# A change to a kernel

A Trainium2 kernel in raw Bass. Each change is traced through the code before it is run; then its result is given, and at the end why.

## The inputs

From the reference program:

~~~python
D_MODEL = 1024
BATCH = 1
SEQ = 256
DEPTH = 1
N_HEADS = 16
N_KV_GROUPS = 4
HEADS_PER_GROUP = N_HEADS // N_KV_GROUPS
D_QK = 96
D_V = 64
CMP_BLOCK = 32
CMP_STRIDE = 16
CMP_HIDDEN = 256
SLC_BLOCK = 64
SLC_TOPN = 16
SLC_QUERY_BLOCK = 64
WINDOW = 512
WIN_QUERY_BLOCK = 128
ATTN_SCALE = D_QK ** -0.5
FORCE_BONUS = 1e6
N_BUCKETS = 32
MAX_DISTANCE = 128
CONV_CHANNELS = D_MODEL
CONV_WIDTH = 31
PEER_HEADS = 8
PEER_NKEYS = 128
PEER_EXPERTS = PEER_NKEYS * PEER_NKEYS
PEER_DQ = 256
PEER_TOPK = 16
PEER_TOKEN_BLOCK = 128
Q_COLS = N_HEADS * D_QK
K_COLS = N_KV_GROUPS * D_QK
V_COLS = N_KV_GROUPS * D_V
NSA_GATE_COLS = 3 * N_HEADS
GLU_COLS = 2 * CONV_CHANNELS
MERGE_COLS = 2 * D_MODEL
IN_SPLITS = (Q_COLS, K_COLS, K_COLS, K_COLS, V_COLS, V_COLS, V_COLS, NSA_GATE_COLS, GLU_COLS, MERGE_COLS)
IN_COLS = sum(IN_SPLITS)
NORM_EPS = 1e-6
NEG_INF = -1e30
kernel_name = 'hybrid_nsa_conformer_peer_block'
~~~

The reference program's inputs, by name, type and shape:

~~~text
x: float32 [1, 256, 1024]
c: float32 [1, 1024]
w_ada: float32 [1, 1024, 6144]
b_ada: float32 [1, 6144]
g_pre_mix: float32 [1, 1024]
g_post_mix: float32 [1, 1024]
g_pre_ffn: float32 [1, 1024]
g_post_ffn: float32 [1, 1024]
rel_table: float32 [32, 16]
w_in: float32 [1, 1024, 7600]
cmp_w1k: float32 [1, 3072, 256]
cmp_w2k: float32 [1, 256, 96]
cmp_pos_k: float32 [1, 32, 96]
cmp_w1v: float32 [1, 2048, 256]
cmp_w2v: float32 [1, 256, 64]
cmp_pos_v: float32 [1, 32, 64]
w_attn_out: float32 [1, 1024, 1024]
conv_w: float32 [1, 31, 1, 1024]
conv_b: float32 [1, 1024]
conv_ln_g: float32 [1, 1024]
conv_ln_b: float32 [1, 1024]
w_conv_out: float32 [1, 1024, 1024]
w_out: float32 [1, 1024, 1024]
peer_wq: float32 [1, 1024, 2048]
peer_subkeys: float32 [1, 8, 2, 128, 128]
peer_u: float32 [1, 16384, 1024]
peer_v: float32 [1, 16384, 1024]
~~~

## The kernel

This version passes the check below. Parts that the changes do not touch are left out, as marked.

~~~python
from contextlib import ExitStack
import numpy as np
# ... lines 3 to 8 stand in the diff
ACT = mybir.ActivationFunctionType
AX = mybir.AxisListType.X
P = 128
D = 1024
DT = D // P
SEQ = 256
TT = SEQ // P
HEADS = 16
GROUPS = 4
REP = HEADS // GROUPS
DQK = 96
DV = 64
CMP_L = 32
CMP_ST = 16
NCMP = SEQ // CMP_ST - 1
HID = 256
SCALE = DQK ** -0.5
BUCKETS = 32
MAXDIST = 128
TAPS = 31
PADT = TAPS - 1
PH = 8
NK = 128
TOPK = 16
NE = PH * TOPK
REV = 2 * SEQ - 1
# ... lines 35 to 47 stand in the diff
    def add(self, ins):
        ins.then_inc(self.sem, 1)
        self.k += 1
        return self.n + self.k
    def link(self, ins):
        self.eng.wait_ge(self.sem, self.add(ins))
    def enter(self, i, per):
        self.base, self.per = self.n + self.k, per
        self.n, self.k = self.base + i * per, 0
    def leave(self, times):
        assert self.k == self.per, self.k
        self.n, self.k = self.base + self.per * times, 0
def build(nc, a, out):
    ctx = ExitStack()
    with ctx:
        def sb(name, shape, dt=F32):
            return ctx.enter_context(nc.sbuf_tensor(name, shape, dt))
        def sem(name):
            return ctx.enter_context(nc.semaphore(name))
        arena = sb("arena", [P, 16, D])
        ring = arena[:, 0:RING, :]
        front = arena[:, 4:8, :].rearrange("p a b -> p (a b)")
# ... lines 70 to 82 stand in the diff
        subk = kT_[:, 0:2 * PH * NK].rearrange("p (m k) -> p m k", k=NK)
        V = sb("V", [P, TT, 2 * GROUPS * DV])
        gates = sb("gates", [P, TT, 3, HEADS])
        upad = upad_.rearrange("p (j t) -> p j t", j=DT)
        y = sb("y", [P, DT, SEQ])
        yf = y[:, :, :].rearrange("p a b -> p (a b)")
        swork = yf[:, 0:512].rearrange("p (m k) -> p m k", k=NK)
        cand = yf[:, 512:1024].rearrange("p (h c) -> p h c", h=2)
        cwork = yf[:, 1024:1536].rearrange("p (h c) -> p h c", h=2)
# ... lines 92 to 101 stand in the diff
        cact = sc[:, 3072:4096]
# ... lines 103 to 115 stand in the diff
        cols = sb("cols", [P, NCOLS])
        mod = sb("mod", [P, 48])
        modst = sb("modst", [P, 8])
        A1 = sb("A1", [P, DT])
# ... lines 120 to 144 left out
        rstd = sb("rstd", [P, 8])
# ... lines 146 to 164 left out
        pb = ctx.enter_context(nc.psum_tensor("pb", [P, 8, 512], F32))
        s_x, s_c, s_cols, s_tbl, s_oh, s_small = (sem(n) for n in
                                                  ("x_in", "c_in", "cols_in", "table_in", "onehot_in", "small_in"))
        ring_in = [sem(f"ring_in{i}") for i in range(RING)]
        ada_in1 = [sem(f"ada_in1_{i}") for i in range(8)]
        ada_in = [sem(f"ada_in{i}") for i in range(8)]
# ... lines 171 to 176 stand in the diff
            sem(n) for n in ("a_evac", "a_v", "a_hk", "a_kc", "a_hv", "a_vc", "a_stdc", "a_z"))
        a_cexp, a_exp, a_pt, a_pct, a_at, a_row, a_h2T, a_q, a_wexp = (
            sem(n) for n in ("a_cexp", "a_exp", "a_pt", "a_pct", "a_at", "a_row", "a_h2T", "a_q", "a_wexp"))
        a_s = sem("a_s")
        a_turn, a_gl, a_dg = sem("a_turn"), sem("a_gl"), sem("a_dg")
        p_rev, p_cmpb, p_xT, p_mean, p_var, p_hk, p_kc, p_hv, p_vc = (
            sem(n) for n in ("p_rev", "p_cmpb", "p_xT", "p_mean", "p_var", "p_hk", "p_kc",
                             "p_hv", "p_vc"))
        p_cs, p_s, p_t, p_ct, p_o, p_at, p_ao, p_row, p_out, p_h2T, p_q, p_sc = (
            sem(n) for n in ("p_cs", "p_s", "p_t", "p_ct", "p_o", "p_at", "p_ao", "p_row", "p_out", "p_h2T",
                             "p_q", "p_sc"))
        v_chain, v_xs, v_hT, v_y, v_vec, v_pos, v_yc, v_sq, v_yn, v_zb = (
            sem(n) for n in ("v_chain", "v_xs", "v_hT", "v_y", "v_vec", "v_pos", "v_yc", "v_sq", "v_yn", "v_zb"))
        v_cs, v_csub, v_st, v_mx, v_coef, v_o, v_at, v_m, v_row, v_x2, v_h2 = (
            sem(n) for n in ("v_cs", "v_csub", "v_st", "v_mx", "v_coef", "v_o", "v_at", "v_m", "v_row", "v_x2",
                             "v_h2"))
        v_idx, v_wsub, v_cf, v_out = sem("v_idx"), sem("v_wsub"), sem("v_cf"), sem("v_out")
        u_in = [sem(f"u_in{i}") for i in range(CH)]
        v_in = [sem(f"v_in{i}") for i in range(CH)]
        u_free, v_free, g_staged, g_turn = sem("u_free"), sem("v_free"), sem("g_staged"), sem("g_turn")
        o_done = sem("o_done")
        rev_dram = nc.dram_tensor("rev_scratch", (HEADS, P, REV), F32).ap()
        def unit_keys(n):
            tt, h = divmod(n, HEADS)
            return tt, h, h // REP, h % REP, P * (tt + 1)
        NU = TT * HEADS
        block = ctx.enter_context(nc.Block())
        @block.sync
# ... lines 205 to 218 stand in the diff
            sp.dma_start(posk[:, :], a["pos_k"]).then_inc(s_small, 16)
# ... lines 220 to 226 stand in the diff
            for t in range(TT):
                sp.wait_ge(v_out, t + 1)
                sp.dma_start(out[t * P:(t + 1) * P, :], x[:, t, :]).then_inc(o_done, 16)
            sp.wait_ge(o_done, 16 * TT)
        @block.gpsimd
        def _(g):
# ... lines 233 to 235 left out
            nc.gpsimd.memset(ones[:, :], 1.0 / D).then_inc(g_const, 1)
            g_ch.link(nc.gpsimd.memset(ident[:, :], 0.0))
            nc.gpsimd.affine_select(out=ident[:, :], in_=ident[:, :], compare_op=ALU.not_equal, fill=1.0, base=0,
                                    pattern=[[-1, P]], channel_multiplier=1).then_inc(g_const, 1)
            nc.gpsimd.iota(iota16[:, :], pattern=[[1, TOPK]], base=0, channel_multiplier=0,
                           allow_small_or_imprecise_dtypes=True).then_inc(g_const, 1)
# ... lines 242 to 265 stand in the diff
                g.sem_inc(g_turn, 1)
                for b in range(SEG):
                    c = k * SEG + b
                    nc.gpsimd.tensor_copy(stage[:, b, :], idx[:, c, :]).then_inc(g_staged, 1)
                    g.wait_ge(g_staged, c + 1)
                    g.sem_inc(g_turn, 1)
                    for s in range(CH):
                        g.wait_ge(u_free, c * CH + (s + 1))
                        g.sem_inc(g_turn, 1)
# ... lines 275 to 278 left out
                    for s in range(CH):
                        g.wait_ge(v_free, c * CH + (s + 1))
                        g.sem_inc(g_turn, 1)
# ... lines 282 to 286 left out
        def _(pe):
            mm = nc.tensor.matmul
            pe.sem_inc(v_free, CH // 2)
            pe.wait_ge(g_const, 4)
            pe.wait_ge(v_xs, TT)
            for j in range(DT):
                for t in range(TT):
                    o = (j % 2) * SEQ + t * P
# ... lines 295 to 317 stand in the diff
            for t in range(TT):
                for n in range(NCMP):
# ... lines 320 to 334 stand in the diff
                last = mm(pb[:, 4, 0:SEQ], ones[:, :], y[:, k, :], start=(k == 0), stop=(k == DT - 1))
            last.then_inc(p_mean, 1)
            def hidden(bank, dk, A, B):
                for hh in range(2):
                    for l in range(CMP_L):
                        src, o = (A, l) if l < CMP_ST else (B, l)
# ... lines 341 to 347 left out
            hidden(5, DQK, kcA, kcB).then_inc(p_hk, 1)
# ... lines 349 to 359 left out
            hidden(7, DV, vcA, vcB).then_inc(p_hv, 1)
            pe.wait_ge(a_hv, 1)
            for g in range(GROUPS):
                for k in range(2):
# ... lines 364 to 376 stand in the diff
            pe.wait_ge(a_stdc, 1)
            def cmp_scores(gi):
                tt, g = divmod(gi, GROUPS)
# ... lines 380 to 392 left out
            def scores(n):
                tt, h, g, hh, keys = unit_keys(n)
                if n >= 2:
                    pe.wait_ge(v_st, n - 1)
# ... lines 397 to 409 left out
            def values(n):
# ... lines 411 to 417 left out
                bank = 6 + hh // 2
# ... lines 419 to 438 left out
            pe.wait_ge(v_at, 2 * GROUPS * TT)
            pe.wait_ge(a_pt, NU)
            pe.wait_ge(a_pct, GROUPS * TT)
            for t in range(TT):
                for jj in range(2):
                    for j in range(4):
                        last = nc.tensor.transpose(pb[:, 2 + 2 * t + jj, j * P:(j + 1) * P],
# ... lines 446 to 459 stand in the diff
                for j in range(DT):
# ... lines 461 to 474 stand in the diff
                for t in range(TT):
                    o = (j % 2) * SEQ + t * P
# ... lines 477 to 496 stand in the diff
            pe.sem_inc(v_free, CH // 2)
            def expert_chunk(t, b, c, first=False):
                for s in range(CH):
# ... lines 500 to 512 left out
        def _(act):
            fn = nc.scalar.activation
            def turn():
                act.sem_inc(a_turn, 1)
            act.wait_ge(s_c, 16)
            fn(cact, cact, ACT.Silu).then_inc(a_c, 1)
            act.wait_ge(s_x, 16)
            for t in range(TT):
                fn(xs[:, t, :], x[:, t, :], ACT.Square, accum_out=ss[:, t:t + 1]).then_inc(a_ss, 1)
            act.wait_ge(a_ss, TT)
            act.wait_ge(g_const, 4)
            fn(std[:, 0:TT], ss[:, 0:TT], ACT.Sqrt, scale=1.0 / D, bias=eps[:, :]).then_inc(a_std, 1)
            def evac(tile, s, dst, func, rows_=P):
# ... lines 526 to 538 stand in the diff
            for t in range(TT):
                o = t * NCMP * HEADS
# ... lines 541 to 560 stand in the diff
            act.wait_ge(p_kc, 1)
            fn(kcT[:, :], pb[0:DQK, 6, 0:GROUPS * NCMP], ACT.Copy).then_inc(a_kc, 1)
            act.wait_ge(p_var, 1)
            fn(stdc[:, :], pb[:, 4, SEQ:2 * SEQ], ACT.Sqrt, bias=eps[:, :]).then_inc(a_stdc, 1)
            act.wait_ge(v_yn, 1)
# ... lines 566 to 576 stand in the diff
                act.wait_ge(v_mx, n + 1)
                if gi >= 2 and hh == 0:
                    act.wait_ge(v_coef, gi - 1)
                for b in range(2):
                    fn(S[:, n % 2, b, 0:keys], S[:, n % 2, b, 0:keys], ACT.Exp, bias=nm[:, n % 2, b:b + 1],
                       accum_out=Z[:, gi % 2, hh, 1 + b:2 + b]).then_inc(a_exp, 1)
            for n in range(NU + 1):
                gi = n // REP
                if n < NU:
                    if n % REP == 0:
                        act.wait_ge(v_csub, gi + 1)
                        fn(Sc[:, :, :], Sc[:, :, :], ACT.Exp).then_inc(a_cexp, 1)
                    exps(n)
                if n >= 1:
# ... lines 591 to 595 left out
                    fn(PT[:, u % 2, 0:2 * P * (tt + 1)], pb[:, 2 + u % 2, 0:2 * P * (tt + 1)],
                       ACT.Copy).then_inc(a_pt, 1)
                if n < NU and n % REP == 1:
                    act.wait_ge(p_ct, gi + 1)
                    if gi >= 1:
                        act.wait_ge(p_o, gi * REP)
                    fn(PcT[0:NCMP, :], pb[0:NCMP, 5, :], ACT.Copy).then_inc(a_pct, 1)
# ... lines 603 to 621 stand in the diff
                act.wait_ge(a_ss, 2 * TT + t + 1)
# ... lines 623 to 634 stand in the diff
                       ACT.Copy).then_inc(a_s, 1)
            def unit_exp(k):
                act.wait_ge(v_wsub, k + 1)
                fn(wgt[:, SEG * k:SEG * (k + 1), :], wgt[:, SEG * k:SEG * (k + 1), :], ACT.Exp).then_inc(a_wexp, 1)
            unit_exp(0)
            for k in range(UNITS):
                if k + 1 < UNITS:
                    unit_exp(k + 1)
                with act.Fori(0, SEG // 2) as i:
                    for b in range(2):
                        c = i * 2 + (SEG * k + b)
                        act.wait_ge(u_free, c * CH + 2 * CH)
                        fn(gl[:, b, :], dot[:, b, :], ACT.Gelu_apprx_tanh).then_inc(a_gl, 1)
                        act.wait_ge(v_cf, c + 1)
                        for s in range(CH):
                            fn(diag[:, b, s, :], ident[:, :], ACT.Copy, scale=cf[:, b, s:s + 1]).then_inc(a_dg, 1)
            for t in range(TT):
# ... lines 652 to 655 left out
                fn(std[:, 6 + t:7 + t], ss[:, 6 + t:7 + t], ACT.Sqrt, scale=1.0 / D, bias=eps[:, :]).then_inc(a_std, 1)
        @block.vector
        def _(dve):
            V_ = nc.vector
            ch = Chain(dve, v_chain)
            dve.sem_inc(u_free, CH)
            def ada_part(i, landed, n, w=adaw):
                for s in range(8):
                    dve.wait_ge(landed[s], n * 16 + 16)
                    V_.tensor_tensor_reduce(out=w[:, s, :], in0=w[:, s, :], in1=cact, scale=1.0, scalar=0.0,
                                            op0=ALU.mult, op1=ALU.add, accum_out=modst[:, s:s + 1]
                                            ).then_inc(ada_used, 1)
                dve.wait_ge(ada_used, i * 8 + 8)
# ... lines 669 to 690 stand in the diff
                    last = V_.tensor_tensor(u, u, y[:, r * 4 + jj, :], ALU.mult)
                    n = ch.add(last)
                dve.wait_ge(v_chain, n)
                for k in range(TAPS):
                    for jj in range(4):
# ... lines 696 to 700 left out
                        else:
                            dve.wait_ge(v_chain, n - 3 + (jj if k == TAPS - 1 else 0))
                            ins = V_.scalar_tensor_tensor(out=y[:, j, :], in0=upad[:, j, k:k + SEQ], scalar=w,
                                                          in1=y[:, j, :], op0=ALU.mult, op1=ALU.add)
                        if k < TAPS - 1:
                            n = ch.add(ins)
# ... lines 707 to 717 stand in the diff
            ch.add(V_.tensor_copy(vec4[:, 2, :], mod[:, 24:32]))
            ch.link(V_.tensor_tensor(vec4[:, 3, :], mod[:, 40:48], cols[:, C_GOF:C_GOF + DT], ALU.mult))
            dve.wait_ge(a_evac, T_V)
            dve.wait_ge(s_small, 64)
            dve.wait_ge(v_hT, DT)
            for dst, src, pos, dk, o in ((kcA, kT[0:DQK, :, 0, :], posk, DQK, 0), (kcB, kT[0:DQK, :, 0, :], posk, DQK, CMP_ST),
                                         (vcA, vcT[0:DV, :, :], posv, DV, 0), (vcB, vcT[0:DV, :, :], posv, DV, CMP_ST)):
                V_.tensor_tensor(
# ... lines 726 to 728 left out
                    ALU.add).then_inc(v_pos, 1)
            dve.wait_ge(p_mean, 1)
            ch.link(V_.tensor_tensor(y[:, :, :], y[:, :, :],
                                     pb[:, 4, 0:SEQ].unsqueeze(1).broadcast_to((P, DT, SEQ)), ALU.subtract))
            V_.tensor_tensor(upad[:, :, 0:SEQ], y[:, :, :], y[:, :, :], ALU.mult).then_inc(v_sq, 1)
            dve.wait_ge(a_stdc, 1)
            ch.link(V_.reciprocal(stdc[:, :], stdc[:, :]))
# ... lines 736 to 742 stand in the diff
                dve.wait_ge(ring_used, T_CO + j + 1)
                V_.tensor_tensor(upad[:, j, 0:SEQ], pb[:, j % 4, 0:SEQ], sig[:, DT + j, :], ALU.mult).then_inc(v_zb, 1)
            dve.wait_ge(tb_in, 16)
            dve.wait_ge(a_cmpb, 1)
            dve.wait_ge(p_vc, 1)
            def cmp_logits(gi):
# ... lines 749 to 752 left out
                V_.scalar_tensor_tensor(out=Sc[:, :, :],
                                        in0=pb[:, 4, 0:REP * NCMP].rearrange("p (h n) -> p h n", h=REP),
                                        scalar=SCALE, in1=tbc[:, tt, g * REP:(g + 1) * REP, :],
                                        op0=ALU.mult, op1=ALU.add).then_inc(v_cs, 1)
                dve.wait_ge(v_cs, gi + 1)
                ch.link(V_.tensor_reduce(nmc[:, :], Sc[:, :, :], AX, ALU.max))
                V_.tensor_tensor(Sc[:, :, :], Sc[:, :, :], nmc[:, :].unsqueeze(2).broadcast_to((P, REP, NCMP)),
                                 ALU.subtract).then_inc(v_csub, 1)
# ... lines 761 to 772 left out
            def combine(gi):
# ... lines 774 to 786 left out
                for pr in range(2):
                    dve.wait_ge(v_o, 2 * gi + pr + 1)
                    o = (g * REP + 2 * pr) * DV
                    V_.tensor_reduce(attn[:, tt, o:o + 2 * DV].rearrange("p (h d) -> p h d", d=DV),
                                     otmp[:, pr, :].rearrange("p (h b d) -> p h d b", h=2, b=3),
                                     AX, ALU.add).then_inc(v_at, 1)
# ... lines 793 to 804 left out
            wide_bank = (0, 1, 6, 7)
            def row(v):
                if v:
                    dve.wait_ge(p_row, v)
# ... lines 809 to 814 stand in the diff
                dve.wait_ge(ring_used, T_AO + j + 1)
# ... lines 816 to 839 stand in the diff
                dve.wait_ge(v_chain, n)
                for m in range(n_rows):
                    ch.add(V_.max_index(idxs(m)[:, 0:8], vals(m)[:, 0:8], src(m)))
                    n = ch.add(V_.match_replace(work(m), vals(m)[:, 0:8], src(m), -3.0e38))
# ... lines 844 to 892 left out
            for k in range(UNITS):
# ... lines 894 to 897 left out
                with dve.Fori(0, SEG // 2) as i:
                    for b in range(2):
                        c = i * 2 + (SEG * k + b)
                        for s in range(CH):
                            dve.wait_ge(u_in[s], c * 16 + 16)
                            V_.tensor_tensor_reduce(out=urow[:, s, :], in0=urow[:, s, :], in1=h2[:, t, :], scale=1.0,
                                                    scalar=0.0, op0=ALU.mult, op1=ALU.add,
                                                    accum_out=dot[:, b, s:s + 1]).then_inc(u_free, 1)
                        dve.wait_ge(a_gl, c + 1)
                        V_.tensor_tensor(cf[:, b, :], gl[:, b, :], wgt[:, c, :], ALU.mult).then_inc(v_cf, 1)
            for t in range(TT):
# ... lines 909 to 915 stand in the diff
def bucket(dist):
    exact = BUCKETS // 2
    nf = np.maximum(dist, 1).astype(np.float32)
    big = exact + (np.log(nf / np.float32(exact)) / np.float32(np.log(MAXDIST / exact)) * np.float32(BUCKETS - exact)).astype(np.int32)
    b = np.where(dist < exact, dist, np.minimum(big, BUCKETS - 1))
# ... lines 921 to 981 left out
~~~

## The check

Each version is built for the chip and then run in the instruction-level simulator with its race detector on. The run must end, and the outputs must be finite and agree with the reference within bounds. A version can fail by a data race, a semaphore race, a deadlock, NaN or inf, wrong values, a read of memory that it has not written, or a refusal by the build. The simulator fills memory that was never written with NaN and refuses most reads of bytes that still belong to an earlier tile.

## Change 1, to the kernel above

~~~diff
--- before.py
+++ after.py
@@ -3,6 +3,7 @@
 import concourse.bass as bass
 from concourse import mybir
 F32 = mybir.dt.float32
+F32R = mybir.dt.float32r
 I32 = mybir.dt.int32
 U32 = mybir.dt.uint32
 ALU = mybir.AluOpType
@@ -35,13 +36,17 @@
 EPS = 1e-6
 NEG = -1e30
 RING = 4
+SPLITS = 2
+ROUND = 8
 CH = 8
 CPT = NE // CH
 SEG = 4
 UNITS = TT * CPT // SEG
 T_GLU, T_MERGE, T_GROUP, T_V, T_CO, T_AO, T_OUT, T_WQ, TILES = 0, 16, 32, 64, 72, 80, 88, 96, 112
+T_PLAIN = T_WQ + 4
 C_BADA, C_GPM, C_GOM, C_GPF, C_GOF, C_CB, C_LG, C_LB, C_CW = 0, 48, 56, 64, 72, 80, 88, 96, 104
 NCOLS = C_CW + TAPS * DT
+VHALF = (2 * GROUPS * DV + 3 * HEADS) // 2
 class Chain:
     def __init__(self, eng, sem):
         self.eng, self.sem, self.n, self.k = eng, sem, 0, 0
@@ -70,13 +75,16 @@
         upad_ = front[:, 0:DT * (PADT + SEQ)]
         vcT = front[:, DT * (PADT + SEQ):DT * (PADT + SEQ) + GROUPS * SEQ].rearrange("p (g t) -> p g t", g=GROUPS)
         adaw = arena[:, 8:16, :]
-        adaw1 = arena[:, 0:8, :]
+        adaw0 = arena[:, 0:8, :]
         w1 = arena[:, 8:16, :].rearrange("p a b -> p (a b)").rearrange("p (l n) -> p l n", n=HID)
         urow = arena[:, 8:16, :]
         def vrow(s):
             return arena[:, (s + 4) % CH, :]
         x = sb("x", [P, TT, D])
-        hT = sb("hT", [P, DT, SEQ])
+        whi = sb("whi", [P, SPLITS, D], F32R)
+        wlo = sb("wlo", [P, SPLITS, D], F32R)
+        xhi = sb("xhi", [P, DT, SEQ], F32R)
+        xlo = sb("xlo", [P, DT, SEQ], F32R)
         qT = sb("qT", [P, HEADS, SEQ])
         kT_ = sb("kT", [P, GROUPS * 3 * SEQ])
         kT = kT_[:, :].rearrange("p (g b t) -> p g b t", g=GROUPS, b=3)
@@ -92,10 +100,12 @@
         oneh = yf[:, 1536:2048].rearrange("p (e c) -> p e c", c=TOPK)
         sig = sb("sig", [P, 2 * DT, SEQ])
         h2 = sig[:, 0:8, :].rearrange("p a b -> p (a b)").rearrange("p (t d) -> p t d", t=TT)
-        tb = sb("tb", [P, HEADS, SEQ])
-        tbf = tb[:, :, :].rearrange("p a b -> p (a b)")
-        ohc = tbf[0:BUCKETS + 1, 0:NCMP * SEQ].rearrange("p (n t) -> p n t", n=NCMP)
-        rows = tbf.rearrange("p (v d) -> p v d", v=4)
+        tb = arena[:, 8:12, :].rearrange("p a b -> p (a b)").rearrange("p (h t) -> p h t", h=HEADS)
+        qf = qT[:, :, :].rearrange("p a b -> p (a b)")
+        ohc = qf[0:BUCKETS + 1, 0:NCMP * SEQ].rearrange("p (n t) -> p n t", n=NCMP)
+        rows = [qf[:, v * D:(v + 1) * D] for v in range(3)] + [V[:, :, :].rearrange("p a b -> p (a b)")]
+        query = qT[:, 0:4, :]
+        h2T = qT[:, 4:12, :]
         sc = sb("sc", [P, 4096])
         xs = sc[:, 0:2048].rearrange("p (t d) -> p t d", t=TT)
         ohr = sc[0:BUCKETS + 1, 2048:2560]
@@ -103,13 +113,12 @@
         kcA, kcB, vcA, vcB = (sc[:, 1024 * i:1024 * i + 1024].rearrange("p (g t) -> p g t", g=GROUPS)
                               for i in range(4))
         attn = xs
-        attnT = sc[:, 2048:4096].rearrange("p (j t) -> p j t", j=DT)
         ssb = sc[:, :].rearrange("p (t m k) -> p t m k", t=TT, k=NK)
         S_ = sb("S", [P, 2 * 2 * SEQ])
         S = S_[:, :].rearrange("p (u b t) -> p u b t", u=2, b=2)
         revsb = S_[0:HEADS, 0:512]
         wide = S_[:, :].rearrange("p (j t) -> p j t", j=DT)
-        junk = S_[:, :]
+        junk = sc[:, 0:1024]
         PT = sb("PT", [P, 2, 512])
         tmp = PT[:, :, :].rearrange("p a b -> p (a b)")
         PcT = sb("PcT", [P, 512])
@@ -171,6 +180,7 @@
         ada_more = [sem(f"ada_more{i}") for i in range(8)]
         rev_out, tb_in, w1_in, sub_in = sem("rev_out"), sem("tb_in"), sem("w1_in"), sem("sub_in")
         ring_used, ada_used = sem("ring_used"), sem("ada_used")
+        w_hi, w_lo, x_hi, x_lo = sem("w_hi"), sem("w_lo"), sem("x_hi"), sem("x_lo")
         g_const, g_rowok, g_chain = sem("g_const"), sem("g_rowok"), sem("g_chain")
         a_c, a_ss, a_std, a_rev, a_cmpb = (sem(n) for n in ("a_c", "a_ss", "a_std", "a_rev", "a_cmpb"))
         a_evac, a_v, a_hk, a_kc, a_hv, a_vc, a_stdc, a_z = (
@@ -205,14 +215,14 @@
         def _(sp):
             sp.dma_start(cact, a["c"].partition_broadcast(P)).then_inc(s_c, 16)
             for s in range(8):
-                sp.dma_start(adaw[:, s, :], a["w_ada"][s]).then_inc(ada_in[s], 16)
+                sp.dma_start(adaw0[:, s, :], a["w_ada"][s]).then_inc(ada_in[s], 16)
             sp.dma_start(cols[:, :], a["cols"]).then_inc(s_cols, 16)
             sp.dma_start(x[:, :, :], a["x"].rearrange("(t p) d -> p t d", p=P)).then_inc(s_x, 16)
             for s in range(8):
-                sp.dma_start(adaw1[:, s, :], a["w_ada"][8 + s]).then_inc(ada_in1[s], 16)
+                sp.dma_start(adaw[:, s, :], a["w_ada"][8 + s]).then_inc(ada_in1[s], 16)
             sp.dma_start(table[0:BUCKETS, :], a["rel_table"]).then_inc(s_tbl, 16)
             for s in range(RING):
-                sp.wait_ge(ada_used, 8 + s + 1)
+                sp.wait_ge(ada_used, s + 1)
                 sp.dma_start(ring[:, s, :], a["w_stream"][s]).then_inc(ring_in[s], 16)
             sp.dma_start(ohr, a["onehot_rev"]).then_inc(s_oh, 16)
             sp.dma_start(ohc, a["onehot_cmp"]).then_inc(s_oh, 16)
@@ -220,7 +230,11 @@
             sp.dma_start(posv[:, :], a["pos_v"]).then_inc(s_small, 16)
             sp.dma_start(w2k[:, :, :], a["w2k"]).then_inc(s_small, 16)
             sp.dma_start(w2v[:, :, :], a["w2v"]).then_inc(s_small, 16)
-            with sp.Fori(1, TILES // RING) as r:
+            with sp.Fori(1, T_PLAIN // RING + 1) as r:
+                for s in range(RING):
+                    sp.wait_ge(w_lo, (r - 1) * RING + s + 1)
+                    sp.dma_start(ring[:, s, :], a["w_stream"][r * RING + s]).then_inc(ring_in[s], 16)
+            with sp.Fori(T_PLAIN // RING + 1, TILES // RING) as r:
                 for s in range(RING):
                     sp.wait_ge(ring_used, (r - 1) * RING + s + 1)
                     sp.dma_start(ring[:, s, :], a["w_stream"][r * RING + s]).then_inc(ring_in[s], 16)
@@ -242,24 +256,59 @@
             g_ch.link(nc.gpsimd.memset(rowok[:, :], 1.0))
             nc.gpsimd.affine_select(out=rowok[:, :], in_=rowok[:, :], compare_op=ALU.is_ge, fill=0.0,
                                     base=-(CMP_L - 1), pattern=[[0, 1]], channel_multiplier=1).then_inc(g_rowok, 1)
+            def split_lo(slot, tile):
+                g.wait_ge(w_hi, tile + 1)
+                g.sem_inc(g_turn, 1)
+                nc.gpsimd.tensor_tensor(wlo[:, slot % SPLITS, :], ring[:, slot % RING, :],
+                                        whi[:, slot % SPLITS, :].bitcast(F32), ALU.subtract).then_inc(w_lo, 1)
+            def ada_load(i):
+                for s in range(8):
+                    g.wait_ge(ada_used, (i - 1) * 8 + s + 1)
+                    g.dma_start(adaw[:, s, :], a["w_ada"][i * 8 + s]).then_inc(ada_more[s], 16)
+            def split_rounds(first, last):
+                with g.Fori(first, last) as r:
+                    for s in range(ROUND):
+                        split_lo(s, r * ROUND + s)
+            for s in range(2):
+                split_lo(s, s)
+            ada_load(2)
+            for s in range(2, ROUND):
+                split_lo(s, s)
+            for s in range(2):
+                split_lo(s, ROUND + s)
+            ada_load(3)
+            for s in range(2, ROUND):
+                split_lo(s, ROUND + s)
+            split_rounds(2, 4)
+            ada_load(4)
             g.wait_ge(a_rev, 1)
             g.dma_start(rev_dram, revsb[:, 0:REV].unsqueeze(1).broadcast_to((HEADS, P, REV))).then_inc(rev_out, 16)
-            g.wait_ge(rev_out, 16)
-            g.wait_ge(p_cmpb, 1)
-            g.dma_start(tb[:, :, :], bass.AP(rev_dram.tensor, P - 1, [[REV - 1, P], [P * REV, HEADS], [1, SEQ]])
-                        ).then_inc(tb_in, 16)
-            with g.Fori(2, 6) as i:
-                for s in range(8):
-                    g.wait_ge(ada_used, (i - 1) * 8 + s + 1)
-                    g.sem_inc(g_turn, 1)
-                    g.dma_start(adaw[:, s, :], a["w_ada"][i * 8 + s]).then_inc(ada_more[s], 16)
+            split_rounds(4, 7)
+            ada_load(5)
+            split_rounds(7, 8)
             g.wait_ge(ada_used, 48)
             g.dma_start(w1[0:DQK, :, :], a["w1k"]).then_inc(w1_in, 16)
+            split_rounds(T_V // ROUND, T_CO // ROUND)
+            for s in range(SPLITS):
+                split_lo(s, T_CO + s)
             g.wait_ge(p_hk, 1)
             g.dma_start(w1[0:DV, :, :], a["w1v"]).then_inc(w1_in, 16)
+            g.wait_ge(rev_out, 16)
+            g.wait_ge(p_hv, 1)
+            g.dma_start(tb, bass.AP(rev_dram.tensor, P - 1, [[REV - 1, P], [P * REV, HEADS], [1, SEQ]])
+                        ).then_inc(tb_in, 16)
+            for s in range(SPLITS, ROUND):
+                split_lo(s, T_CO + s)
+            for s in range(SPLITS):
+                split_lo(s, T_AO + s)
             g.wait_ge(p_s, NU)
             g.dma_start(subk, a["subkeys"]).then_inc(sub_in, 16)
-            g.wait_ge(p_hv, 1)
+            for s in range(SPLITS, ROUND):
+                split_lo(s, T_AO + s)
+            split_rounds(T_OUT // ROUND, T_WQ // ROUND)
+            for s in range(T_PLAIN - T_WQ):
+                split_lo(s, T_WQ + s)
+            g.wait_ge(v_st, NU)
             g.wait_ge(v_m, DT)
             with g.Fori(0, UNITS) as k:
                 g.wait_ge(v_idx, k + 1)
@@ -295,23 +344,26 @@
                     last = nc.tensor.transpose(pb[:, 4 + j // 2, o:o + P], xs[:, t, j * P:(j + 1) * P], ident[:, :])
                 if j % 2:
                     last.then_inc(p_xT, 1)
-            def landed(tile):
-                pe.wait_ge(ring_in[tile % RING], 16 * (tile // RING + 1))
-            def column_tile(bank, slot, src):
+            def column_tile(bank, slot, tile):
+                w = slot % SPLITS
+                pe.wait_ge(w_hi, tile + 1)
                 for k in range(DT):
-                    last = mm(pb[:, bank, 0:SEQ], ring[:, slot, k * P:(k + 1) * P], src[:, k, :],
-                              start=(k == 0), stop=(k == DT - 1))
+                    mm(pb[:, bank, 0:SEQ], whi[:, w, k * P:(k + 1) * P], xhi[:, k, :], start=(k == 0), stop=False)
+                for k in range(DT):
+                    mm(pb[:, bank, 0:SEQ], whi[:, w, k * P:(k + 1) * P], xlo[:, k, :], start=False, stop=False)
+                pe.wait_ge(w_lo, tile + 1)
+                for k in range(DT):
+                    last = mm(pb[:, bank, 0:SEQ], wlo[:, w, k * P:(k + 1) * P], xhi[:, k, :],
+                              start=False, stop=(k == DT - 1))
                 last.then_inc(ring_used, 1)
             def column_round(r, first=False):
-                for s in range(RING):
-                    pe.wait_ge(ring_in[s], r * 16 + 16)
-                    if not first:
-                        pe.wait_ge(a_evac, (r - 1) * RING + (s + 1))
-                    column_tile(s, s, hT)
-            pe.wait_ge(v_hT, DT)
+                for s in range(ROUND):
+                    if not first or s >= 4:
+                        pe.wait_ge(a_evac, r * ROUND + (s - 3))
+                    column_tile(s % 4, s, r * ROUND + s)
+            pe.wait_ge(x_lo, DT)
             column_round(0, first=True)
-            with pe.Fori(1, T_MERGE // RING) as r:
-                column_round(r)
+            column_round(1)
             pe.wait_ge(s_tbl, 16)
             pe.wait_ge(s_oh, 32)
             mm(pb[0:HEADS, 4, :], table[:, :], ohr, start=True, stop=True).then_inc(p_rev, 1)
@@ -320,15 +372,18 @@
                     o = (t * NCMP + n) * HEADS
                     last = mm(pb[:, 5, o:o + HEADS], ohc[:, n, t * P:(t + 1) * P], table[:, :], start=True, stop=True)
             last.then_inc(p_cmpb, 1)
-            with pe.Fori(T_MERGE // RING, T_V // RING) as r:
+            with pe.Fori(T_MERGE // ROUND, T_V // ROUND) as r:
                 column_round(r)
             pe.wait_ge(a_evac, T_V)
             for k in range(DT):
-                landed(T_V + k)
+                w = k % SPLITS
+                pe.wait_ge(w_lo, T_V + k + 1)
                 for t in range(TT):
-                    h = hT[:, k, t * P:(t + 1) * P]
-                    mm(pb[:, t, :], h, ring[:, k % RING, 0:512], start=(k == 0), stop=(k == DT - 1))
-                    last = mm(pb[:, 2 + t, 0:48], h, ring[:, k % RING, 512:560], start=(k == 0), stop=(k == DT - 1))
+                    for hf in range(2):
+                        cols_ = slice(hf * VHALF, (hf + 1) * VHALF)
+                        for xp, wp in ((xhi, whi), (xlo, whi), (xhi, wlo)):
+                            last = mm(pb[:, 2 * t + hf, 0:VHALF], xp[:, k, t * P:(t + 1) * P], wp[:, w, cols_],
+                                      start=(k == 0 and xp is xhi and wp is whi), stop=(k == DT - 1 and wp is wlo))
                 last.then_inc(ring_used, 1)
             pe.wait_ge(v_y, 2)
             for k in range(DT):
@@ -364,13 +419,12 @@
                     last = mm(pb[0:NCMP, 5, g * DV:(g + 1) * DV], hidv[:, k, g * NCMP:(g + 1) * NCMP], w2v[:, k, :],
                               start=(k == 0), stop=(k == 1))
             last.then_inc(p_vc, 1)
-            pe.wait_ge(a_z, DT)
-            pe.wait_ge(a_v, 4)
-            for j in range(DT):
-                landed(T_CO + j)
+            pe.wait_ge(x_lo, 2 * DT)
+            pe.wait_ge(a_v, 6)
+            for j in range(DT):
                 if j >= 4:
                     pe.wait_ge(v_zb, j - 3)
-                column_tile(j % 4, j % RING, y)
+                column_tile(j % 4, j, T_CO + j)
             pe.wait_ge(a_kc, 1)
             pe.wait_ge(a_vc, 1)
             pe.wait_ge(v_zb, DT)
@@ -446,14 +500,13 @@
                                                    attn[:, t, (4 * jj + j) * P:(4 * jj + j + 1) * P], ident[:, :])
                     last.then_inc(p_at, 1)
             wide_bank = (0, 1, 6, 7)
-            pe.wait_ge(a_at, 4)
+            pe.wait_ge(x_lo, 2 * DT + 4)
             pe.wait_ge(v_o, 2 * GROUPS * TT)
             for j in range(DT):
-                landed(T_AO + j)
                 if j >= 4:
                     pe.wait_ge(v_m, j - 3)
-                column_tile(wide_bank[j % 4], j % RING, attnT)
-            for v in range(4):
+                column_tile(wide_bank[j % 4], j, T_AO + j)
+            def row(v):
                 pe.wait_ge(v_row, v + 1)
                 if v >= 2:
                     pe.wait_ge(a_row, v - 1)
@@ -461,14 +514,21 @@
                     last = mm(pb[:, 2 + 2 * (v % 2) + j // 4, (j % 4) * P:(j % 4 + 1) * P], wide[:, j, :], ident[:, :],
                               start=True, stop=True)
                 last.then_inc(p_row, 1)
-            pe.wait_ge(v_m, DT)
+            for v in range(2):
+                row(v)
             for k in range(DT):
-                landed(T_OUT + k)
+                w = k % SPLITS
+                pe.wait_ge(x_lo, 2 * DT + 4 + k + 1)
+                pe.wait_ge(w_lo, T_OUT + k + 1)
                 for t in range(TT):
                     for hf in range(2):
-                        last = mm(pb[:, 6 * t + hf, :], y[:, k, t * P:(t + 1) * P],
-                                  ring[:, k % RING, hf * 512:(hf + 1) * 512], start=(k == 0), stop=(k == DT - 1))
+                        cols_ = slice(hf * 512, (hf + 1) * 512)
+                        for xp, wp in ((xhi, whi), (xlo, whi), (xhi, wlo)):
+                            last = mm(pb[:, 6 * t + hf, :], xp[:, k, t * P:(t + 1) * P], wp[:, w, cols_],
+                                      start=(k == 0 and xp is xhi and wp is whi), stop=(k == DT - 1 and wp is wlo))
                 last.then_inc(ring_used, 1)
+            for v in range(2, 4):
+                row(v)
             pe.wait_ge(v_h2, TT)
             pe.wait_ge(a_row, 4)
             for j in range(DT):
@@ -477,20 +537,28 @@
                     last = nc.tensor.transpose(pb[:, 2 + j // 2, o:o + P], h2[:, t, j * P:(j + 1) * P], ident[:, :])
                 if j % 2:
                     last.then_inc(p_h2T, 1)
-            pe.wait_ge(a_h2T, 4)
+            pe.wait_ge(x_lo, 3 * DT + 8)
             pe.wait_ge(sub_in, 16)
             for m in range(2 * PH + 1):
                 if m < 2 * PH:
-                    landed(T_WQ + m)
                     if m >= 2:
                         pe.wait_ge(a_q, m - 1)
-                    column_tile(m % 2, m % RING, hT)
+                    if T_WQ + m < T_PLAIN:
+                        column_tile(m % 2, m, T_WQ + m)
+                    else:
+                        pe.wait_ge(ring_in[m % RING], 16 * ((T_WQ + m) // RING + 1))
+                        if T_WQ + m == T_PLAIN:
+                            pe.wait_ge(a_h2T, 4)
+                        for k in range(DT):
+                            last = mm(pb[:, m % 2, 0:SEQ], ring[:, m % RING, k * P:(k + 1) * P], h2T[:, k, :],
+                                      start=(k == 0), stop=(k == DT - 1))
+                        last.then_inc(ring_used, 1)
                 if m >= 1:
                     pe.wait_ge(a_q, m)
                     if m >= 3:
                         pe.wait_ge(a_s, m - 2)
                     for t in range(TT):
-                        last = mm(pb[:, 2 + (m - 1) % 2, t * NK:(t + 1) * NK], qT[:, m - 1, t * P:(t + 1) * P],
+                        last = mm(pb[:, 2 + (m - 1) % 2, t * NK:(t + 1) * NK], query[:, (m - 1) % 4, t * P:(t + 1) * P],
                                   subk[:, m - 1, :], start=True, stop=True)
                     last.then_inc(p_sc, 1)
             pe.wait_ge(ring_used, TILES)
@@ -526,13 +594,26 @@
                 act.wait_ge(ring_used, tile + (s + 1))
                 turn()
                 fn(dst, pb[0:rows_, s % 4, 0:SEQ], func).then_inc(a_evac, 1)
-            act.wait_ge(v_hT, DT)
-            with act.Fori(0, T_MERGE // RING) as r:
-                for s in range(RING):
+            def split_hi(slot, tile):
+                act.wait_ge(ring_in[slot % RING], tile_landed(slot, tile))
+                if not isinstance(tile, int) or tile >= SPLITS:
+                    act.wait_ge(ring_used, tile + (1 - SPLITS))
+                turn()
+                fn(whi[:, slot % SPLITS, :], ring[:, slot % RING, :], ACT.Copy).then_inc(w_hi, 1)
+            def tile_landed(slot, tile):
+                return (tile - slot % RING) * (16 // RING) + 16
+            split_hi(0, 0)
+            split_hi(1, 1)
+            for j in range(DT):
+                act.wait_ge(v_hT, j + 1)
+                fn(xhi[:, j, :], y[:, j, :], ACT.Copy).then_inc(x_hi, 1)
+            with act.Fori(0, T_MERGE // ROUND) as r:
+                for s in range(ROUND):
+                    split_hi(s + SPLITS, r * ROUND + (s + SPLITS))
                     if s % 2 == 0:
-                        evac(r * RING, s, upad[:, r * 2 + s // 2, PADT:PADT + SEQ], ACT.Copy)
+                        evac(r * ROUND, s, upad[:, r * 4 + s // 2, PADT:PADT + SEQ], ACT.Copy)
                     else:
-                        evac(r * RING, s, y[:, r * 2 + s // 2, :], ACT.Sigmoid)
+                        evac(r * ROUND, s, y[:, r * 4 + s // 2, :], ACT.Sigmoid)
             act.wait_ge(p_rev, 1)
             fn(revsb, pb[0:HEADS, 4, :], ACT.Copy).then_inc(a_rev, 1)
             act.wait_ge(p_cmpb, 1)
@@ -541,20 +622,27 @@
                 last = fn(tbc[:, t, :, :],
                           pb[:, 5, o:o + NCMP * HEADS].rearrange("p (n h) -> p h n", n=NCMP), ACT.Copy)
             last.then_inc(a_cmpb, 1)
-            with act.Fori(0, (T_GROUP - T_MERGE) // RING) as r:
-                for s in range(RING):
-                    evac(r * RING + T_MERGE, s, sig[:, r * RING + s, :], ACT.Sigmoid)
+            with act.Fori(0, (T_GROUP - T_MERGE) // ROUND) as r:
+                for s in range(ROUND):
+                    split_hi(s + SPLITS, r * ROUND + (s + SPLITS + T_MERGE))
+                    evac(r * ROUND + T_MERGE, s, sig[:, r * ROUND + s, :], ACT.Sigmoid)
             with act.Fori(0, GROUPS) as g:
-                for s in range(REP):
-                    evac(g * 8 + T_GROUP, s, qT[0:DQK, g * REP + s, :], ACT.Copy, DQK)
-                for s in range(REP, 7):
-                    evac(g * 8 + T_GROUP, s, kT[0:DQK, g, s - REP, :], ACT.Copy, DQK)
-                evac(g * 8 + T_GROUP, 7, vcT[0:DV, g, :], ACT.Copy, DV)
+                for s in range(ROUND):
+                    split_hi(s + SPLITS, g * ROUND + (s + SPLITS + T_GROUP))
+                    if s < REP:
+                        evac(g * ROUND + T_GROUP, s, qT[0:DQK, g * REP + s, :], ACT.Copy, DQK)
+                    elif s < ROUND - 1:
+                        evac(g * ROUND + T_GROUP, s, kT[0:DQK, g, s - REP, :], ACT.Copy, DQK)
+                    else:
+                        evac(g * ROUND + T_GROUP, s, vcT[0:DV, g, :], ACT.Copy, DV)
+            for s in range(ROUND):
+                split_hi(s + SPLITS, T_V + s + SPLITS)
             act.wait_ge(ring_used, T_CO)
             for t in range(TT):
-                fn(V[:, t, :], pb[:, t, :], ACT.Copy).then_inc(a_v, 1)
-            for t in range(TT):
-                fn(gates[:, t, :, :], pb[:, 2 + t, 0:48], ACT.Sigmoid).then_inc(a_v, 1)
+                fn(V[:, t, 0:VHALF], pb[:, 2 * t, 0:VHALF], ACT.Copy).then_inc(a_v, 1)
+                fn(V[:, t, VHALF:512], pb[:, 2 * t + 1, 0:512 - VHALF], ACT.Copy).then_inc(a_v, 1)
+            for t in range(TT):
+                fn(gates[:, t, :, :], pb[:, 2 * t + 1, 512 - VHALF:VHALF], ACT.Sigmoid).then_inc(a_v, 1)
             act.wait_ge(p_hk, 1)
             fn(hidk[:, :, 0:GROUPS * NCMP], pb[:, 5, 0:P].rearrange("p (a b) -> p a b", a=2)[:, :, 0:GROUPS * NCMP],
                ACT.Gelu_apprx_tanh).then_inc(a_hk, 1)
@@ -566,11 +654,16 @@
             for j in range(DT):
                 fn(y[:, j, :], y[:, j, :], ACT.Silu, scale=cols[:, C_LG + j:C_LG + j + 1],
                    bias=cols[:, C_LB + j:C_LB + j + 1]).then_inc(a_z, 1)
+            for j in range(DT):
+                act.wait_ge(a_z, j + 1)
+                fn(xhi[:, j, :], y[:, j, :], ACT.Copy).then_inc(x_hi, 1)
             act.wait_ge(p_hv, 1)
             fn(hidv[:, :, 0:GROUPS * NCMP], pb[:, 7, 0:P].rearrange("p (a b) -> p a b", a=2)[:, :, 0:GROUPS * NCMP],
                ACT.Gelu_apprx_tanh).then_inc(a_hv, 1)
             act.wait_ge(p_vc, 1)
             fn(vcv[:, :], pb[0:NCMP, 5, 0:GROUPS * DV], ACT.Copy).then_inc(a_vc, 1)
+            for s in range(ROUND):
+                split_hi(s + SPLITS, T_CO + s + SPLITS)
             def exps(n):
                 tt, h, g, hh, keys = unit_keys(n)
                 gi = n // REP
@@ -603,19 +696,31 @@
             for t in range(TT):
                 for jj in range(2):
                     act.wait_ge(p_at, 2 * t + jj + 1)
-                    fn(attnT[:, 4 * jj:4 * jj + 4, t * P:(t + 1) * P],
-                       pb[:, 2 + 2 * t + jj, :].rearrange("p (j t) -> p j t", j=4), ACT.Copy).then_inc(a_at, 1)
-            for v in range(4):
+                    fn(xhi[:, 4 * jj:4 * jj + 4, t * P:(t + 1) * P],
+                       pb[:, 2 + 2 * t + jj, :].rearrange("p (j t) -> p j t", j=4), ACT.Copy).then_inc(x_hi, 1)
+            for s in range(ROUND):
+                split_hi(s + SPLITS, T_AO + s + SPLITS)
+            act.wait_ge(ring_used, T_OUT)
+            for j in range(DT):
+                act.wait_ge(v_m, j + 1)
+                fn(xhi[:, j, :], y[:, j, :], ACT.Copy).then_inc(x_hi, 1)
+            def row(v):
                 act.wait_ge(p_row, v + 1)
-                fn(rows[:, v, :], pb[:, 2 + 2 * (v % 2):4 + 2 * (v % 2), :].rearrange("p a b -> p (a b)"),
+                fn(rows[v], pb[:, 2 + 2 * (v % 2):4 + 2 * (v % 2), :].rearrange("p a b -> p (a b)"),
                    ACT.Copy).then_inc(a_row, 1)
+            for v in range(2):
+                row(v)
+            for s in range(ROUND):
+                split_hi(s + SPLITS, T_OUT + s + SPLITS)
             act.wait_ge(ring_used, T_WQ)
-            act.wait_ge(p_row, 4)
+            act.wait_ge(p_row, 2)
             for t in range(TT):
                 fn(junk, pb[:, 6 * t:6 * t + 2, :].rearrange("p a b -> p (a b)"), ACT.Square,
                    accum_out=ss[:, 2 + t:3 + t]).then_inc(a_ss, 1)
                 act.wait_ge(a_ss, TT + t + 1)
             fn(std[:, 2:4], ss[:, 2:4], ACT.Sqrt, scale=1.0 / D, bias=eps[:, :]).then_inc(a_std, 1)
+            for v in range(2, 4):
+                row(v)
             for t in range(TT):
                 act.wait_ge(v_x2, t + 1)
                 fn(junk, x[:, t, :], ACT.Square, accum_out=ss[:, 4 + t:5 + t]).then_inc(a_ss, 1)
@@ -623,12 +728,18 @@
             fn(std[:, 4:6], ss[:, 4:6], ACT.Sqrt, scale=1.0 / D, bias=eps[:, :]).then_inc(a_std, 1)
             for b in range(4):
                 act.wait_ge(p_h2T, b + 1)
-                fn(hT[:, 2 * b:2 * b + 2, :], pb[:, 2 + b, :].rearrange("p (a t) -> p a t", a=2),
+                fn(xhi[:, 2 * b:2 * b + 2, :], pb[:, 2 + b, :].rearrange("p (a t) -> p a t", a=2),
+                   ACT.Copy).then_inc(x_hi, 1)
+            for b in range(4):
+                act.wait_ge(x_lo, 3 * DT + 4 + b + 1)
+                fn(h2T[:, 2 * b:2 * b + 2, :], pb[:, 2 + b, :].rearrange("p (a t) -> p a t", a=2),
                    ACT.Copy).then_inc(a_h2T, 1)
             for m in range(2 * PH + 1):
                 if m < 2 * PH:
+                    if T_WQ + m + SPLITS < T_PLAIN:
+                        split_hi(m + SPLITS, T_WQ + m + SPLITS)
                     act.wait_ge(ring_used, T_WQ + m + 1)
-                    fn(qT[:, m, :], pb[:, m % 2, 0:SEQ], ACT.Copy).then_inc(a_q, 1)
+                    fn(query[:, m % 4, :], pb[:, m % 2, 0:SEQ], ACT.Copy).then_inc(a_q, 1)
                 if m >= 1:
                     act.wait_ge(p_sc, m)
                     fn(ssb[:, :, m - 1, :], pb[:, 2 + (m - 1) % 2, 0:TT * NK].rearrange("p (t k) -> p t k", t=TT),
@@ -669,22 +780,29 @@
                 ch.link(V_.tensor_tensor(mod[:, bass.ds(i * 8, 8)], modst[:, :], cols[:, bass.ds(i * 8 + C_BADA, 8)], ALU.add))
             dve.wait_ge(a_c, 1)
             dve.wait_ge(s_cols, 16)
-            ada_part(0, ada_in, 0)
+            ada_part(0, ada_in, 0, adaw0)
             dve.wait_ge(a_std, 1)
             ch.link(V_.reciprocal(rstd[:, 0:TT], std[:, 0:TT]))
             for t in range(TT):
                 V_.tensor_scalar(xs[:, t, :], x[:, t, :], rstd[:, t:t + 1], None, ALU.mult).then_inc(v_xs, 1)
-            ada_part(1, ada_in1, 0, adaw1)
+            ada_part(1, ada_in1, 0)
+            def split_x(j, n):
+                dve.wait_ge(x_hi, n + 1)
+                V_.tensor_tensor(xlo[:, j, :], y[:, j, :], xhi[:, j, :].bitcast(F32), ALU.subtract).then_inc(x_lo, 1)
             ch.link(V_.scalar_tensor_tensor(out=A1[:, :], in0=mod[:, 8:16], scalar=1.0, in1=cols[:, C_GPM:C_GPM + DT],
                                             op0=ALU.add, op1=ALU.mult))
             for j in range(DT):
                 dve.wait_ge(p_xT, j // 2 + 1)
                 o = (j % 2) * SEQ
-                V_.tensor_scalar(hT[:, j, :], pb[:, 4 + j // 2, o:o + SEQ], A1[:, j:j + 1], mod[:, j:j + 1],
+                V_.tensor_scalar(y[:, j, :], pb[:, 4 + j // 2, o:o + SEQ], A1[:, j:j + 1], mod[:, j:j + 1],
                                  ALU.mult, ALU.add).then_inc(v_hT, 1)
+                if j:
+                    split_x(j - 1, j - 1)
+            split_x(DT - 1, DT - 1)
             ch.link(V_.memset(upad[:, :, 0:PADT], 0.0))
+            ada_part(2, ada_more, 0)
             with dve.Fori(0, 2) as r:
-                ch.enter(r, 4 * TAPS + 4 - 4)
+                ch.enter(r, 4 * TAPS + 4 - 4 + 1)
                 for jj in range(4):
                     dve.wait_ge(a_evac, r * 8 + (2 * jj + 2))
                     u = upad[:, r * 4 + jj, PADT:PADT + SEQ]
@@ -707,11 +825,9 @@
                         elif jj == 3:
                             ins.then_inc(v_y, 1)
                 dve.wait_ge(v_y, r + 1)
+                ada_part(r + 3, ada_more, r + 1)
             ch.leave(2)
-            with dve.Fori(2, 6) as i:
-                ch.enter(i - 2, 1)
-                ada_part(i, ada_more, i - 2)
-            ch.leave(4)
+            ada_part(5, ada_more, 3)
             ch.add(V_.tensor_tensor(vec4[:, 0, :], mod[:, 16:24], cols[:, C_GOM:C_GOM + DT], ALU.mult))
             ch.add(V_.scalar_tensor_tensor(out=vec4[:, 1, :], in0=mod[:, 32:40], scalar=1.0,
                                            in1=cols[:, C_GPF:C_GPF + DT], op0=ALU.add, op1=ALU.mult))
@@ -736,7 +852,9 @@
             dve.wait_ge(v_sq, 1)
             V_.tensor_tensor(y[:, :, :], y[:, :, :], stdc[:, :].unsqueeze(1).broadcast_to((P, DT, SEQ)),
                              ALU.mult).then_inc(v_yn, 1)
-            dve.wait_ge(a_v, 4)
+            for j in range(DT):
+                split_x(j, DT + j)
+            dve.wait_ge(a_v, 6)
             dve.wait_ge(g_rowok, 1)
             ch.add(V_.tensor_scalar(gates[:, 0, 0, :], gates[:, 0, 0, :], rowok[:, :], None, ALU.mult))
             for j in range(DT):
@@ -809,6 +927,12 @@
                 else:
                     dve.wait_ge(p_t, NU)
                 V_.tensor_copy(wide, vec4[:, v, :].unsqueeze(2).broadcast_to((P, DT, P))).then_inc(v_row, 1)
+            for t in range(TT):
+                for jj in range(2):
+                    dve.wait_ge(x_hi, 2 * DT + 2 * t + jj + 1)
+                    part = (slice(None), slice(4 * jj, 4 * jj + 4), slice(t * P, (t + 1) * P))
+                    V_.tensor_tensor(xlo[part], pb[:, 2 + 2 * t + jj, :].rearrange("p (j t) -> p j t", j=4),
+                                     xhi[part].bitcast(F32), ALU.subtract).then_inc(x_lo, 1)
             row(0)
             dve.wait_ge(p_o, NU)
             for j in range(DT):
@@ -816,24 +940,32 @@
                 ch.link(V_.tensor_tensor(tmp[:, 0:SEQ], pb[:, wide_bank[j % 4], 0:SEQ], sig[:, j, :], ALU.mult))
                 V_.tensor_tensor(y[:, j, :], tmp[:, 0:SEQ], upad[:, j, 0:SEQ], ALU.add).then_inc(v_m, 1)
                 dve.wait_ge(v_m, j + 1)
-            for v in range(1, 4):
+            row(1)
+            for j in range(DT):
+                split_x(j, 2 * DT + 4 + j)
+            for v in range(2, 4):
                 row(v)
-            dve.wait_ge(a_row, 4)
+            dve.wait_ge(a_row, 1)
             dve.wait_ge(a_std, 2)
             ch.link(V_.reciprocal(rstd[:, 2:4], std[:, 2:4]))
             for t in range(TT):
                 ch.link(V_.scalar_tensor_tensor(out=tmp, in0=pb[:, 6 * t:6 * t + 2, :].rearrange("p a b -> p (a b)"),
-                                                scalar=rstd[:, 2 + t:3 + t], in1=rows[:, 0, :],
+                                                scalar=rstd[:, 2 + t:3 + t], in1=rows[0],
                                                 op0=ALU.mult, op1=ALU.mult))
                 V_.tensor_tensor(x[:, t, :], x[:, t, :], tmp, ALU.add).then_inc(v_x2, 1)
                 dve.wait_ge(v_x2, t + 1)
             dve.wait_ge(a_std, 3)
+            dve.wait_ge(a_row, 4)
             ch.link(V_.reciprocal(rstd[:, 4:6], std[:, 4:6]))
             for t in range(TT):
                 ch.link(V_.scalar_tensor_tensor(out=h2[:, t, :], in0=x[:, t, :], scalar=rstd[:, 4 + t:5 + t],
-                                                in1=rows[:, 1, :], op0=ALU.mult, op1=ALU.mult))
-                V_.tensor_tensor(h2[:, t, :], h2[:, t, :], rows[:, 2, :], ALU.add).then_inc(v_h2, 1)
+                                                in1=rows[1], op0=ALU.mult, op1=ALU.mult))
+                V_.tensor_tensor(h2[:, t, :], h2[:, t, :], rows[2], ALU.add).then_inc(v_h2, 1)
             dve.wait_ge(v_h2, TT)
+            for b in range(4):
+                dve.wait_ge(x_hi, 3 * DT + 4 + b + 1)
+                V_.tensor_tensor(xlo[:, 2 * b:2 * b + 2, :], pb[:, 2 + b, :].rearrange("p (a t) -> p a t", a=2),
+                                 xhi[:, 2 * b:2 * b + 2, :].bitcast(F32), ALU.subtract).then_inc(x_lo, 1)
             def top16(n_rows, src, work, vals, idxs):
                 for m in range(n_rows):
                     n = ch.add(V_.max(vals(m)[:, 0:8], src(m)))
@@ -909,7 +1041,7 @@
                 dve.wait_ge(a_std, 4 + t)
                 ch.link(V_.reciprocal(rstd[:, 6 + t:7 + t], std[:, 6 + t:7 + t]))
                 ch.link(V_.scalar_tensor_tensor(out=tmp, in0=pb[:, 4 + 2 * t:6 + 2 * t, :].rearrange("p a b -> p (a b)"),
-                                                scalar=rstd[:, 6 + t:7 + t], in1=rows[:, 3, :],
+                                                scalar=rstd[:, 6 + t:7 + t], in1=rows[3],
                                                 op0=ALU.mult, op1=ALU.mult))
                 V_.tensor_tensor(x[:, t, :], x[:, t, :], tmp, ALU.add).then_inc(v_out, 1)
                 dve.wait_ge(v_out, t + 1)
~~~

### Trace

1. The hunks in order.
- Constants: F32R, SPLITS=2, ROUND=8, T_PLAIN=100, VHALF=(512+48)/2=280.
- Buffers: `hT` and tensor `tb` go. `whi`, `wlo`, `xhi`, `xlo` come. `tb` aliases arena 8:12. `ohc`, `rows[0:3]`, `query` and `h2T` alias qT, and `rows[3]` aliases V. `junk` moves to sc.
- Semaphores `w_hi`, `w_lo`, `x_hi`, `x_lo`.
- SP: modulation parts 0 and 1 swap places; ring refills wait on `w_lo`, later `ring_used`.
- GpSimd: `split_lo` interleaved with loads.
- PE: three-product tiles, rounds of eight, V in banks 0..3, rows split around OUT, late WQ tiles plain.
- ACT: `split_hi`, x high parts, new evacuations.
- DVE: x low parts, modulation inside the convolution loop, rows reordered.

2. Space. Growth is 4*8192 - 8192 - 16384 = 8192 bytes per partition. The visible large tensors sum to about 192,256 bytes (arena 65,536; splits 32,768; qT, sig, sc 16,384 each; kT 12,288; and others), against the Trainium skill's roughly 208 KiB usable SBUF. Allocations 120 to 164 are partly left out, so the total cannot be formed. This stays a residual risk.

3. Ring reuse. Can SP overwrite a tile still being split? Refill of tile 4 waits `w_lo` 1, and `split_lo` waits `w_hi` 1, so both readers are finished. `Fori(1, 26)` ends with tile 103 waiting `w_lo` 100; the low splits number exactly 100. `Fori(26, 28)`: tile 104 waits `ring_used` 101, which is tile 100 read directly by PE; tile 111 waits 108. Counts match.

4. `tile_landed`: tile 0 gives 16. In merge, tile 18 has slot 2, giving (18-2)*4+16=80, the fifth load of ring_in[2]. Tile 99, slot 3, gives 400, the twenty-fifth. Right.

5. Can `whi` be overwritten early? `split_hi` of tile T waits `ring_used` T-1, so tile T-2 is consumed. PE waited on `w_lo` T-1 before that, so GpSimd also finished reading. `wlo` inherits this through `w_hi` T+1. The ACT sequence is 0, 1, then 2..17, 18..33, 34..65, 66..73, 74..81, 82..89, 90..97, 98, 99: every tile once.

6. PSUM of rounds. Tile T uses bank T%4 and waits `a_evac` T-3 through `r * ROUND + (s - 3)`. At T=4 this is 1, at T=16 it is 13, at T=63 it is 60. Each names the evacuation of tile T-4.

7. First x operand. y now carries h. ACT copies it to xhi, and DVE's `split_x` waits `x_hi`. PE waits `x_lo` 8. ACT's sigmoid evacuation into y waits `ring_used`, hence after every split read. adaw0 covers arena 0:8; ring load s waits `ada_used` s+1, and upad is written only after part 0 is waited for.

8. Does GpSimd deadlock among its loads? `ada_load(2)` needs `ada_used` 16, which DVE reaches without PE tiles. `ada_load(3)` needs 24, from part 2 before the loop. `ada_load(4)` needs 32, from part 3 after `a_evac` 8, while GpSimd has already split to tile 31. `ada_load(5)` needs 40, from part 4 after `a_evac` 16. The final 48 follows. Loop calls (3, n=1), (4, n=2), then (5, n=3) wait for 32, 48, 64 on `ada_more`. One `link` per call matches the `+ 1` in `ch.enter`.

9. V phase. Banks 2t+hf are 0..3, each with its own 280-column group; start is set only at k=0 with hi*hi. V takes 280+232 columns and gates take columns 232:280 of the odd bank, 48 wide. `a_v` totals 6, and both printed waits say 6. The Trainium skill's warning about one `first_mm` clearing another group's bits is not met, since no bank holds two open groups.

10. CO phase. ACT refills xhi after `ring_used` 72, and DVE writes xlo behind `x_hi`. PE waits `x_lo` 16. GpSimd has tiles 72 and 73 ready, waits `p_hk` and `p_hv`, then splits 74..79. PE reaches `p_hv` before any CO tile, so no cycle forms. ACT's tiles 80 and 81 need `ring_used` 79 and 80 and refills from `w_lo` 77 and 78; GpSimd supplies those before its `p_s` wait.

11. `tb` is filled after `p_hv`, when w1v was read, and urow loads wait `v_st` NU. `ohc` in qT is read before `p_cmpb`; ACT waits for it before q evacuations. The rev DMA ends before tb is issued.

12. AO phase. ACT writes xhi in four blocks, x_hi 17..20; DVE then reads the same PSUM banks, so the two do not collide. PE's 20 matches `2 * DT + 4`, and rows use banks 2..5 only afterwards. DVE's row(1) waits `p_row` 1, which PE issues after AO; PE row(1) waits `v_row` 2. ACT's OUT copies wait `ring_used` 88 and `v_m`. There is no cycle.

13. OUT. The old `v_m` DT wait is gone. PE waits `x_lo` 21, and `split_x(0)` follows the whole waited `v_m` loop on DVE, so banks 0, 1, 6, 7 are free. Rows 2 and 3 follow OUT: PE row(2) needs `a_row` 1, row(3) needs 2. DVE row(3) needs `p_row` 3, reachable because all OUT splits precede it. `a_row` 1 suffices for rows[0]; 4 is waited for before rows[1] and [2]. The moved junk lies over attn, whose last read precedes `p_at`.

14. PEER. Does h2T overwrite rows[1:3]? ACT waits `x_lo` 29..32, after the DVE reads. query slot 0 covers rows[0], read earlier still. The second read of bank 2 by ACT precedes `a_q` 1 on its strict FIFO queue, and PE waits `a_q` 1 before writing bank 2. A query slot written at m was read at m-4, while ACT already waited `p_sc` m-1. At tile 100 PE waits `a_h2T` 4.

15. Operands. Matmuls have float32r on both sides; splits are written as float32r and read back through a float32 bitcast. The GpSimd split touches only SBUF, and DVE takes one PSUM input. hi*hi + lo*hi + hi*lo keeps the error small. The Trainium skill says little more on float32r matmul rules.

16. The forecast is a pass. The riskiest new access is the reuse of qT as rows, query and h2T, closed by `act.wait_ge(x_lo, 3 * DT + 4 + b + 1)` behind DVE's `v_h2` wait. The unseen allocations leave a build refusal as the main alternative.

Verdict before the run: it passes the check (chance of passing: 80 in 100).

### Result

The version passed the check.

## Why change 1 passed

A near version failed with a data race:

~~~text
RaceCondition: Single-core race (core 0)
WRITE(S) without proper synchronization with prior op READ(S) which is PE instruction #2666, but this WRITE is only synchronized with PE instructions through #2665.
Prior Instruction I-3117 :  PE Matmult wait:S[a_row]>=1 out=[dt.float32@pb_set+1024:[[4096, 128], [1, 128]]] in=[dt.float32@ident_set:[[128, 128], [1, 128]], dt.float32@S_set:[[1024, 128], [1, 128]]] start_tensor_calc=True stop_tensor_calc=True tile_size=(128, 128) tile_position=(0, 0) 
[cut]
~~~

From that version to this one:

~~~diff
--- before.py
+++ after.py
@@ -119,5 +119,5 @@
         revsb = S_[0:HEADS, 0:512]
         wide = S_[:, :].rearrange("p (j t) -> p j t", j=DT)
-        junk = S_[:, :]
+        junk = sc[:, 0:1024]
         PT = sb("PT", [P, 2, 512])
         tmp = PT[:, :, :].rearrange("p a b -> p (a b)")
~~~

The change lets ACT square the OUT result before rows 2 and 3 are formed. ACT now waits `act.wait_ge(ring_used, T_WQ)` and `act.wait_ge(p_row, 2)`, where the old code waited `p_row` 4. PE now runs `for v in range(2, 4): row(v)` after OUT, where the old code formed all four rows before it, and each row reads `wide`, a view of `S_`. With `junk = S_[:, :]`, ACT's Square would overwrite `wide` while PE reads it.

The near version's message fits. Its prior read waits `a_row`>=1, reads `S_set` and writes `pb_set+1024`, which is bank 2. That is the first matmul of row(2). The unordered write is synchronized only through #2665, likely the last OUT matmul, which raises `ring_used`. The message does not name the writer; the Square into `junk` is likely.

`junk = sc[:, 0:1024]` removes the overlap. Those bytes are part of `attn`, last read by PE's transposes. ACT has waited for all four `p_at` increments before squaring the OUT result, and it writes `ssb` only later, behind its own `a_ss` waits. In the kernel before the change, `p_row` 4 ordered the use of `S_`.

The deciding rule, that a write must be ordered after earlier reads of the same bytes, comes from the message; the overlap comes from the code.

On a chip. No chip run of this version is shown, and a pass in the simulator leaves that open.

The trace in hindsight. The forecast was right. Step 13 decided it in part: "The moved junk lies over attn, whose last read precedes `p_at`" shows the new place is free. It left out ACT's own `p_at` waits, and why `S_` had stopped being free once rows 2 and 3 moved behind OUT and the wait fell from `p_row` 4 to 2. Step 16 ranked the qT aliases as riskiest, while the near version broke on `junk`.

Step 14 is false in "A query slot written at m was read at m-4": the slot held query m-4, which PE reads in iteration m-3 and counts as `p_sc` m-3. ACT's earlier wait for `p_sc` m-1 still covers it. The same step's "query slot 0 covers rows[0]" is also false: a slot is 256 columns and `rows[0]` is 1024, so the four slots together cover it. DVE's reads of `rows[0]` come before all of them.

Step 2's total rested on left-out allocations; the build's success settles that doubt, and the operand doubt of step 15 for this build.

To carry over. When a wait is lowered so that an engine starts earlier, check every output of its instructions, discarded ones such as `junk` included, against the reads the old wait covered. Then check the last reader of the bytes the scratch moves to.
